# A change to a kernel

A Trainium2 kernel in Tile. Each change is traced through the code before it is run; then its result is given, and at the end why.

## The inputs

From the reference program:

~~~python
D_MODEL = 1024
BATCH = 1
SEQ = 1024
DEPTH = 1
GRID_W = 64
NA_WIDTH = D_MODEL // 2
NA_HEADS = 8
NA_HEAD_DIM = NA_WIDTH // NA_HEADS
WIN_ROWS_MAX = 8
WIN_COLS = 16
POOL_WIDTH = D_MODEL - NA_WIDTH
POOL_WINDOWS = (2, 4, 8, 16)
POOL_GROUPS = len(POOL_WINDOWS)
POOL_GROUP_DIM = POOL_WIDTH // POOL_GROUPS
MIX_WIDTH = NA_WIDTH + POOL_WIDTH
IN_WIDTH = 3 * NA_WIDTH + POOL_WIDTH
D_FF = -(-8 * D_MODEL // (3 * 256)) * 256
EPS = 1e-6
kernel_name = "hybrid_neighbourhood_attn_multiscale_pool_block"
_drawn_inputs = setup_inputs
def setup_inputs(seed: int = 0) -> dict:
    key = jax.random.key(seed)
    ks = jax.random.split(key, 14)
    f32 = jnp.float32
    nrm = lambda k, shape, fan_in: jax.random.normal(k, shape, f32) * fan_in ** -0.5
    gain = lambda k, shape: 1.0 + 0.02 * jax.random.normal(k, shape, f32)
    return {
        "x": jax.random.normal(ks[0], (BATCH, SEQ, D_MODEL), f32),
        "norm1_g": gain(ks[1], (DEPTH, D_MODEL)),
        "w_in": nrm(ks[2], (DEPTH, D_MODEL, IN_WIDTH), D_MODEL),
        "q_norm_g": gain(ks[3], (DEPTH, NA_HEAD_DIM)),
        "k_norm_g": gain(ks[4], (DEPTH, NA_HEAD_DIM)),
        "rpb": 0.1 * jax.random.normal(ks[5], (DEPTH, NA_HEADS, 2 * WIN_ROWS_MAX - 1, 2 * WIN_COLS - 1), f32),
        "w_pool": nrm(ks[6], (DEPTH, POOL_GROUPS, POOL_GROUP_DIM, POOL_GROUP_DIM), POOL_GROUP_DIM),
        "pool_scale": gain(ks[7], (DEPTH, POOL_WIDTH)),
        "w_out": nrm(ks[8], (DEPTH, MIX_WIDTH, D_MODEL), MIX_WIDTH),
        "norm2_g": gain(ks[9], (DEPTH, D_MODEL)),
        "w_gate": nrm(ks[10], (DEPTH, D_MODEL, D_FF), D_MODEL),
        "w_up": nrm(ks[11], (DEPTH, D_MODEL, D_FF), D_MODEL),
        "w_down": nrm(ks[12], (DEPTH, D_FF, D_MODEL), D_FF),
    }
def setup_inputs(seed=0):
    import zlib
    import numpy as np
    out = dict(_drawn_inputs(seed))
    spreads = {}
    factors = {'norm1_g': 4.401,
     'q_norm_g': 8.0,
     'k_norm_g': 8.0,
     'rpb': 17.868,
     'pool_scale': 4.978,
     'norm2_g': 12.57}
    for name, (base, spread) in spreads.items():
        noise = np.random.default_rng([zlib.crc32(name.encode()), seed]).standard_normal(out[name].shape)
        drawn = base * np.exp(spread * noise) if base else spread * noise
        out[name] = __import__('jax').numpy.asarray(drawn.astype(out[name].dtype))
    for name, factor in factors.items():
        out[name] = (out[name] * factor).astype(out[name].dtype)
    return out
~~~

## The kernel

This version passes the check below. Parts that the changes do not touch are left out, as marked.

~~~python
from contextlib import ExitStack
import concourse.bass as bass
import concourse.tile as tile
from concourse import mybir
from concourse._compat import with_exitstack
from concourse.masks import make_identity
F32 = mybir.dt.float32
F32R = mybir.dt.float32r
AF = mybir.ActivationFunctionType
ALU = mybir.AluOpType
AX = mybir.AxisListType
PSUM = bass.MemoryType.PSUM
P = 128
DM = 1024
T = 1024
KC = DM // P
NT = T // P
NPAIR = 4
HD = 64
DFF = 2816
NFC = DFF // P
EPS = 1e-6
NEG = -1.0e30
BIG = 3.0e38
CG0 = [0, 1, 3, 4]
COLPAT = [0, 1, 1, 2]
QR = [[0, 1], [0, 1, 2], [1, 2, 3], [2, 3]]
RQ = [[0, 1], [0, 1, 2], [1, 2, 3], [2, 3]]
BCOL = [0, 256, 256, 640]
BW = 896
LAG = 2
KE = 2
W0 = 42
KSS = 6
WARM = 17
CYC = [3, 3, 3, 4, 4, 4, 4, 4, 4, 4, 4, 5, 5, 5, 4, 4]
R0 = 22
FIRST = [3, 3, 4, 4, 4, 4, 4, 4, 4, 4, 4]
CYC3 = CYC
WCYC = [1] + [2] * 10 + [3]
POOL_W = [2, 4, 8, 16]
DGROUPS = [3, 4, 4]
NPF = NFC // 2
EARLY = 4
RING = 8
SLOTS = 45
@with_exitstack
def hybrid_block(ctx, tc, xT, xt, w1, wu, rpbx, wpool, wout, wgu, wd, g2, sm, out):
    nc = tc.nc
    cp = ctx.enter_context(tc.tile_pool(name="cp", bufs=1))
    sp = ctx.enter_context(tc.tile_pool(name="sp", bufs=SLOTS))
    tq = ctx.enter_context(tc.tile_pool(name="tq", bufs=3))
    mmp = ctx.enter_context(tc.tile_pool(name="mmp", bufs=4, space=PSUM))
    ssp = ctx.enter_context(tc.tile_pool(name="ssp", bufs=1, space=PSUM))
    ptp = ctx.enter_context(tc.tile_pool(name="ptp", bufs=2, space=PSUM))
    pop = ctx.enter_context(tc.tile_pool(name="pop", bufs=1, space=PSUM))
    def slot(dt, name, shape=None):
        return sp.tile(shape or [P, 1024], dt, tag="t4", name=name)
    def touch(a):
        nc.gpsimd.memset(a.bitcast(F32)[:, 0:1], 0.0)
    def bank(pool, name):
        return pool.tile([P, 512], F32, tag="b", name=name)
    sm_sb = cp.tile([P, 14], F32, name="sm_sb")
    g1_sb, psc_sb, gqk = sm_sb[:, 0:8], sm_sb[:, 8:12], sm_sb[:, 12:14]
    qscale = cp.tile([P, 1], F32, name="qscale")
    ident = cp.tile([P, P], F32, name="ident")
    make_identity(nc, ident)
    vx = cp.tile([P, NT], F32, name="vx")
    evx = cp.tile([P, NT], F32, name="evx")
    rstd = cp.tile([P, NT], F32, name="rstd")
    pin = pin_act = pin_dve = False
    def mm(*a, **k):
        i = nc.tensor.matmul(*a, **k)
        if pin:
            tc.keep_in_program_order(i)
    def tr(*a):
        i = nc.tensor.transpose(*a)
        if pin:
            tc.keep_in_program_order(i)
    def rsqrt(pool, y, v, n, nm):
        a = pool.tile([P, n], F32, name=f"rsq_{nm}", tag=f"rsq{n}")
        keep(nc.scalar.activation(a, v, AF.Ln))
        keep(nc.scalar.activation(y, a, AF.Exp, scale=-0.5))
        keepd(nc.vector.tensor_tensor(out=a, in0=y, in1=y, op=ALU.mult))
        keepd(nc.vector.scalar_tensor_tensor(out=a, in0=a, scalar=-0.5, in1=v, op0=ALU.mult, op1=ALU.mult))
        keepd(nc.vector.scalar_tensor_tensor(out=y, in0=a, scalar=1.5, in1=y, op0=ALU.add, op1=ALU.mult))
    def keep(i):
        if pin_act:
            tc.keep_in_program_order(i)
    def keepd(i):
        if pin_dve:
            tc.keep_in_program_order(i)
    def split(h, l, src):
        keep(nc.scalar.copy(h, src))
        keepd(nc.vector.tensor_tensor(out=l, in0=src, in1=h.bitcast(F32), op=ALU.subtract))
    raws = {}
    def fetch(key, src, shape, mk=None):
        name = "raw_" + "_".join(str(i) for i in key)
        raws[key] = mk(name) if mk else slot(F32, name, shape)
        nc.sync.dma_start(out=raws[key], in_=src)
    def cook(key, h, l):
        split(h, l, raws.pop(key))
    def mm3(ps, lh, ll, rh, rl, start, stop):
        mm(ps, lh, rh, start=start, stop=False)
        mm(ps, lh, rl, start=False, stop=False)
        mm(ps, ll, rh, start=False, stop=stop)
    xh, xl = [], []
    wp_h, wp_l = {}, {}
    def fetch_w1(p, kk):
        fetch(("w1", p, kk), w1[p, :, 2 * kk : 2 * kk + 2, :], [P, 2, 384])
    def fetch_first():
        w = slot(F32, "raw_w1_0_0", [P, 2, 384])
        x = slot(F32, "raw_x_0")
        raws["w1", 0, 0], raws["x", 0] = w, x
        nc.sync.dma_start(out=x[:, :512], in_=xT[0][:, :512])
        nc.sync.dma_start(out=w[:, 0], in_=w1[0, :, 0, :])
        nc.scalar.dma_start(out=sm_sb, in_=sm)
        nc.sync.dma_start(out=x[:, 512:], in_=xT[0][:, 512:])
        nc.sync.dma_start(out=w[:, 1], in_=w1[0, :, 1, :])
# ... lines 120 to 133 left out
    def cook_w1(p, kk):
        for _ in cook_w1_(p, kk):
            pass
    acc = None
    def cook_x_(k):
        nonlocal acc
# ... lines 140 to 143 left out
        for c in range(0, T, n):
            cs = slice(c, c + n)
            keep(nc.scalar.activation(h[:, cs], raw[:, cs], AF.Copy, scale=g1_sb[:, k : k + 1]))
            nc.vector.scalar_tensor_tensor(
# ... lines 148 to 151 left out
                op0=ALU.mult,
                op1=ALU.subtract,
            )
            yield
        sq = slot(F32, f"xsq_{k}")
        nc.scalar.activation(sq, raw, AF.Square)
        if k:
            m = 512 if k == KC - 1 else 0
            nc.gpsimd.tensor_tensor(out=acc[:, m:], in0=acc[:, m:], in1=sq[:, m:], op=ALU.add)
            if m:
                nc.vector.tensor_tensor(out=acc[:, :m], in0=acc[:, :m], in1=sq[:, :m], op=ALU.add)
# ... lines 163 to 166 left out
    def cook_x(k):
        for _ in cook_x_(k):
            pass
    kT, qT, vn, vs = {}, {}, {}, {}
    def proj_mm(p, t, ps, k):
        mm3(
            ps[:, :384],
            xh[k][:, t * P : t * P + P],
            xl[k][:, t * P : t * P + P],
            wp_h[p, k],
            wp_l[p, k],
            k == 0,
            k == KC - 1,
        )
    def proj_pass(p, t, ps, k, i):
        ts_ = slice(t * P, t * P + P)
        mm(
            ps[:, :384],
            (xl if i == 2 else xh)[k][:, ts_],
            (wp_l if i == 1 else wp_h)[p, k],
            start=k == 0 and i == 0,
            stop=k == KC - 1 and i == 2,
        )
    def proj_alloc(p):
        qf = slot(F32, f"qf_{p}")
        kh = slot(F32R, f"kh_{p}")
        kl = slot(F32R, f"kl_{p}")
        vnh = slot(F32R, f"vnh_{p}", [P, NT, P])
        vnl = slot(F32R, f"vnl_{p}", [P, NT, P])
        kT[p], qT[p], vn[p] = (kh, kl), qf, (vnh, vnl)
        for a in (qf, kh, kl, vnh[:, 0], vnl[:, 0]):
            touch(a)
    qks = {}
    y8s = {}
    def proj_stats(p, tt, pss, mid=None):
        v8 = tq.tile([P, 8], F32, name=f"v8_{p}_{tt}", tag="v8")
        y8 = tq.tile([P, 8], F32, name=f"y8_{p}_{tt}", tag="y8")
        y8s[p, tt] = y8
        for i, ps in enumerate(pss):
            t = 2 * tt + i
            sq = tq.tile([P, 256], F32, name=f"sq_{p}_{t}", tag="sq", bufs=2)
            keep(nc.scalar.activation(sq, ps[:, :256], AF.Square))
            s4 = tq.tile([P, 4], F32, name=f"s4_{p}_{t}", tag="s4")
            keepd(
                nc.vector.tensor_reduce(
                    out=s4, in_=sq.rearrange("p (h d) -> p h d", d=HD), axis=AX.X, op=ALU.add
                )
            )
            keepd(
                nc.vector.tensor_scalar(
                    out=v8[:, 4 * i : 4 * i + 4],
                    in0=s4,
                    scalar1=1.0 / HD,
                    scalar2=evx[:, t : t + 1],
# ... lines 221 to 223 left out
            )
        if mid:
            mid(p, tt, pss)
        rsqrt(tq, y8, v8, 8, f"q{p}_{tt}")
    def proj_norm(p, tt, pss):
        y8 = y8s.pop((p, tt))
        qk = []
        for i, ps in enumerate(pss):
            qn = tq.tile([P, 256], F32, name=f"qn_{p}_{2 * tt + i}", tag="qn", bufs=4)
# ... lines 233 to 242 left out
    def proj_vals(p, tt, pss):
        vnh, vnl = vn[p]
        for i, ps in enumerate(pss):
            t = 2 * tt + i
            keep(nc.scalar.activation(vnh[:, t, :], ps[:, 256:384], AF.Copy, scale=rstd[:, t : t + 1]))
            keepd(
                nc.vector.scalar_tensor_tensor(
# ... lines 250 to 253 left out
                    op0=ALU.mult,
                    op1=ALU.subtract,
                )
            )
    def proj_evac_a(p, tt, pss):
        proj_stats(p, tt, pss)
        proj_norm(p, tt, pss)
        proj_vals(p, tt, pss)
    def proj_evac_b(p, tt, pool=ptp):
        (kh, kl), qf = kT[p], qT[p]
        qk = qks.pop((p, tt))
        pt = bank(pool, f"qkt_{p}_{tt}")
        for s in range(2):
            for i in range(2):
                tr(
                    pt[:, s * 256 + i * P : s * 256 + i * P + P], qk[i][:, s * P : s * P + P], ident
                )
        c = slice(tt * 256, tt * 256 + 256)
        keep(nc.scalar.activation(qf[:, c], pt[:, 0:256], AF.Copy, scale=qscale))
        split(kh[:, c], kl[:, c], pt[:, 256:512])
    def proj_shift(p):
        vs[p] = tuple(slot(F32R, f"vs{n}_{p}", [P, 2, 4, P]) for n in "hl")
        for nat, sh in zip(vn[p], vs[p]):
            n4 = nat.bitcast(F32).rearrange("p (r c) n -> p r c n", c=2)
            s4 = sh.bitcast(F32)
            nc.sync.dma_start(out=s4[0:96, 0], in_=n4[32:128, :, 0, :])
            nc.sync.dma_start(out=s4[96:128, 0], in_=n4[0:32, :, 1, :])
            nc.sync.dma_start(out=s4[0:32, 1], in_=n4[96:128, :, 0, :])
            nc.sync.dma_start(out=s4[32:128, 1], in_=n4[0:96, :, 1, :])
    mixf = {}
    wps = []
    def u_pool(up, hook):
        ones = up.tile([P, P], F32, name="ones", bufs=1)
        nc.gpsimd.memset(ones, 1.0)
        edge = up.tile([P, 4, 16], F32, name="edge", bufs=1)
        for g, w in enumerate(POOL_W):
            h = w // 2
            for t in range(h):
                nc.gpsimd.memset(edge[:, g, t : t + 1], w / float(t + h))
            for t in range(1, h):
                nc.gpsimd.memset(edge[:, g, 8 + t : 9 + t], w / float(w - t))
        rb = slot(F32, "rstd_bc")
        for half in range(2):
            ps = bank(ssp, f"rb_{half}")
            dg = up.tile([P, 4, P], F32, name=f"dg_{half}", tag="dg", bufs=1)
            for i in range(4):
                t = 4 * half + i
                nc.vector.tensor_scalar(
                    out=dg[:, i], in0=ident, scalar1=rstd[:, t : t + 1], scalar2=None, op0=ALU.mult
                )
            mm(ps, ones, dg.rearrange("p i n -> p (i n)"), start=True, stop=True)
            nc.vector.tensor_copy(rb[:, half * 512 : half * 512 + 512], ps)
        us = {}
        def u_mm(g):
            wh, wl = wus[g]
            u = up.tile([P, T + 32], F32, name=f"u_{g}", tag="u")
            us[g] = u
            nc.gpsimd.memset(u[:, 0:16], 0.0)
            nc.gpsimd.memset(u[:, T + 16 : T + 32], 0.0)
            uv = u[:, 16 : 16 + T].rearrange("p (r k c e) -> p r c k e", r=4, k=4, c=8)
            rv = rb.rearrange("p (r c k e) -> p r c k e", r=4, c=8, k=4)
            for half in range(2):
# ... lines 316 to 320 left out
                for i in range(2):
                    R = 2 * half + i
# ... lines 323 to 325 left out
        def u_win(g):
# ... lines 327 to 331 left out
            while step < w:
                nx = up.tile([P, T + 32], F32, name=f"pw_{g}_{step}", tag="pw")
# ... lines 334 to 357 left out
            nc.vector.scalar_tensor_tensor(
                out=d, in0=cur[:, o : o + T], scalar=1.0 / w, in1=u[:, o : o + T], op0=ALU.mult, op1=ALU.subtract
            )
            split(dh, dl, d)
# ... lines 362 to 387 left out
    def fetch_wu(g):
        fetch(("wu", g), wu[g], [P, KC, P])
    def cook_wu(g):
        wus[g] = (slot(F32R, f"wuh_{g}", [P, KC, P]), slot(F32R, f"wul_{g}", [P, KC, P]))
        cook(("wu", g), *wus[g])
    sq_ = ExitStack()
    qp = sq_.enter_context(tc.tile_pool(name="qp", bufs=1))
    qbd = []
    for i in range(2):
        pair = []
        for s in "hl":
            q_ = qp.tile([P, 4, 2, 64], F32R, name=f"qbd{s}{i}")
            nc.gpsimd.memset(q_.bitcast(F32), 0.0)
            pair.append(q_)
        qbd.append(pair)
    su = ExitStack()
    up = su.enter_context(tc.tile_pool(name="up", bufs=2))
    fetch_first()
    warm = slot(F32R, "warm", [P, 256])
    nc.vector.memset(warm.bitcast(F32), 0.0)
    ps = bank(ptp, "warm_ps")
    for _ in range(WARM):
# ... lines 410 to 419 left out
    for i in range(4):
# ... lines 421 to 423 left out
        else:
            g = cook_w1_(0, 0)
            next(g)
            for _ in cook_x_(0):
                next(g, None)
        cook_x(2 * i + 1)
    pin_act = False
    one1 = up.tile([P, 1], F32, name="one1", bufs=1)
    nc.gpsimd.memset(one1, 1.0)
    fetch_wu(1)
    proj_alloc(0)
# ... lines 435 to 438 left out
    for k in range(KC):
# ... lines 440 to 454 left out
        if k == KSS:
            nc.vector.tensor_scalar(
                out=vx, in0=ss_ps, scalar1=1.0 / DM, scalar2=EPS, op0=ALU.mult, op1=ALU.add
            )
            nc.vector.tensor_scalar(out=evx, in0=vx, scalar1=EPS, scalar2=None, op0=ALU.mult)
            rsqrt(tq, rstd, vx, NT, "x")
            nc.vector.scalar_tensor_tensor(
                out=qscale, in0=gqk[:, 0:1], scalar=-(HD**-0.5), in1=gqk[:, 1:2], op0=ALU.mult, op1=ALU.mult
            )
    pin_act = pin_dve = True
    def pair(tt):
        pss = pj[2 * tt : 2 * tt + 2]
        proj_stats(0, tt, pss, proj_vals)
        proj_norm(0, tt, pss)
    def turn(tt):
        proj_evac_b(0, tt, (mmp, mmp, pop, ptp)[tt])
# ... lines 471 to 485 left out
    cook(("wp",), *wps)
    u_win = u_pool(up, lambda: turn(3))
    def attn_alloc(p):
        mf = slot(F32, f"mixf_{p}")
        mixf[p] = mf
        touch(mf)
        proj_shift(p)
    nbs = {}
    def load_bias(p, b):
        if b == 2:
            nbs[p, 2] = nbs[p, 1]
            return
        nb = ap.tile([P, BW], F32, name=f"nb_{p}_{b}", tag="nb", bufs=2)
        nc.sync.dma_start(out=nb, in_=rpbx[p, COLPAT[b]])
        nc.gpsimd.tensor_scalar(out=nb, in0=nb, scalar1=-1.0, scalar2=1.0, op0=ALU.mult, op1=ALU.mult)
        nbs[p, b] = nb
    def spread_q(p, b):
        qv = qT[p].rearrange("p (q b i) -> p q b i", q=4, b=4)
        bh, bl = qbd[b % 2]
        for qs in (slice(0, 2), slice(2, 4)):
            for j in range(2):
                pr = slice(64 * j, 64 * j + 64)
                nc.scalar.copy(bh[pr, qs, j, :], qv[pr, qs, b, :])
                nc.gpsimd.tensor_tensor(
                    out=bl[pr, qs, j, :],
                    in0=qv[pr, qs, b, :],
                    in1=bh[pr, qs, j, :].bitcast(F32),
                    op=ALU.subtract,
                )
    units = [(p, b, Q) for p in range(NPAIR) for b in range(4) for Q in range(4)]
    es, pos = {}, {}
    def scores(p, b, Q):
# ... lines 518 to 521 left out
        rs = QR[Q]
        n = len(rs) * P
        ps = bank(ssp, f"s_{p}_{b}_{Q}")
        rsl = slice(rs[0], rs[-1] + 1)
# ... lines 526 to 534 left out
        e = tp.tile([P, 384], F32, name=f"e_{p}_{b}_{Q}", tag="e", bufs=4)
        m = tp.tile([P, 1], F32, name=f"m_{p}_{b}_{Q}", tag="m")
        nc.vector.tensor_tensor_reduce(
# ... lines 538 to 543 left out
            op1=ALU.min,
            accum_out=m,
        )
        sm = tp.tile([P, 1], F32, name=f"sm_{p}_{b}_{Q}", tag="sm")
        nc.scalar.activation(e[:, :n], e[:, :n], AF.Exp, bias=m, scale=-1.0, accum_out=sm)
        r = tp.tile([P, 1], F32, name=f"r_{p}_{b}_{Q}", tag="r")
        nc.vector.reciprocal(r, sm)
        nc.gpsimd.tensor_scalar(
            out=e[:, :n], in0=e[:, :n], scalar1=r, scalar2=1.0, op0=ALU.mult, op1=ALU.mult
        )
        es[p, b, Q] = e
    def transposes(p, b, Q):
        e = es.pop((p, b, Q))
        rs = QR[Q]
        n = len(rs) * P
        pt = bank(ptp, f"pt_{p}_{b}_{Q}")
        for i in range(len(rs)):
            tr(pt[:, i * P : i * P + P], e[:, i * P : i * P + P], ident)
        at = [0, 1, 4, 7][Q]
        sel = slice(at, at + 2 * len(rs) - 1, 2)
        split(pthl[0][:, sel, :], pthl[1][:, sel, :], pt[:, :n].rearrange("p (r i) -> p r i", i=P))
    def values(p, b, R):
# ... lines 566 to 568 left out
        q0 = RQ[R][0]
        nq = len(RQ[R])
        if b == 0 or b == 3:
            vh, vl = (a[:, 2 * R + (b == 3), :] for a in vn[p])
# ... lines 573 to 586 left out
    def step(u):
        if u < len(units):
            p, b, Q = units[u]
            if b == 0 and Q == 0:
                attn_alloc(p)
            nxt = units[u + 4 - Q] if u + 4 - Q < len(units) else None
            if nxt and Q == 1:
                load_bias(*nxt[:2])
            if nxt and Q == 2:
                spread_q(*nxt[:2])
            scores(p, b, Q)
        if 0 <= u - LAG < len(units):
            transposes(*units[u - LAG])
        if 0 <= u - LAG - 1 < len(units):
            p, b, Q = units[u - LAG - 1]
            for R in ((), (0,), (1,), (2, 3))[Q]:
                values(p, b, R)
    late = []
    def flush():
        while late:
            proj_evac_b(late.pop(), 3)
# ... lines 608 to 651 left out
    def alloc_mix(cs, hfs=(0, 1)):
        if len(cs) == 2:
            for hf in hfs:
                for nm in range(2):
                    s_ = slot(F32R, f"mx_{cs[0]}_{hf}_{nm}", [P, 2, 512])
                    for i, c in enumerate(cs):
                        mix[c, hf, nm] = s_[:, i]
        else:
            for nm in range(2):
                s_ = slot(F32R, f"mx_{cs[0]}_{nm}")
                for hf in range(2):
                    mix[cs[0], hf, nm] = s_[:, 512 * hf : 512 * hf + 512]
    def split_mix(c, hf, eh=nc.scalar, el=nc.gpsimd):
        src = mixf[c][:, 512 * hf : 512 * hf + 512]
        h, l = mix[c, hf, 0], mix[c, hf, 1]
        if eh is nc.scalar:
            eh.copy(h, src)
        else:
            eh.tensor_copy(h, src)
        el.tensor_tensor(out=l, in0=src, in1=h.bitcast(F32), op=ALU.subtract)
    def first_mix(cs):
        alloc_mix(cs, (0,))
        split_mix(cs[0], 0, nc.gpsimd, nc.vector)
        split_mix(cs[1], 0, nc.scalar, nc.vector)
    def first_wo(kk):
# ... lines 677 to 690 left out
    def fetch_wo(c2, nh):
        fetch(("wo", c2, nh), wout[c2, nh], [P, 2, 512])
    def cook_wo(c2, nh):
        ts_ = [slot(F32R, f"wo_{c2}_{nh}_{nm}", [P, 2, 512]) for nm in range(2)]
        raw = raws.pop(("wo", c2, nh))
        for i in range(2):
            split(ts_[0][:, i], ts_[1][:, i], raw[:, i])
        for i in range(2):
            for nm in range(2):
                wo[2 * c2 + i, nh, nm] = ts_[nm][:, i]
    def w_out(t, nh, cs, n):
        ps = bank(mmp, f"pw_{t}_{nh}_{n}")
        ns = slice(nh * 512, nh * 512 + 512)
        ts_ = slice(t % 4 * P, t % 4 * P + P)
        hf = t // 4
        for i, c in enumerate(cs):
            mm3(
                ps,
                mix[c, hf, 0][:, ts_],
                mix[c, hf, 1][:, ts_],
                wo[c, nh, 0],
                wo[c, nh, 1],
                i == 0,
                i == len(cs) - 1,
            )
            yield
        nc.vector.tensor_tensor(out=x2[t][:, ns], in0=ps, in1=x2[t][:, ns], op=ALU.add)
    six = (4, 5, 6, 7, 0, 1)
    eight = six + (2, 3)
    x2 = []
    def g_dense():
        for p in range(1, 4):
            yield from g_proj(p)
        for cs in ((4, 5), (6, 7), (0, 1)):
            alloc_mix(cs, (1,))
        x2.extend(slot(F32, f"x2_{t}") for t in range(NT))
        for t in range(4):
            nc.sync.dma_start(out=x2[t], in_=xt[t])
        yield "wo"
        gs = [w_out(t, 0, six, 0) for t in range(3)]
        for i in range(len(six)):
            for g in gs:
                next(g)
                yield
        for g in gs:
            next(g, None)
        for c2 in (2, 3):
            fetch_wo(c2, 1)
# ... lines 739 to 742 left out
        cook_wo(0, 1)
        for c2 in (1,):
            fetch_wo(c2, 0)
            fetch_wo(c2, 1)
        for t in range(4):
            for i, _ in enumerate(w_out(t, 1, six, 0)):
                if i % 3 == 2 and t < 3:
                    split_mix(six[2 * t + i // 3], 1, nc.scalar, (nc.gpsimd, nc.vector)[i // 3])
                yield
            nc.sync.dma_start(out=x2[4 + t], in_=xt[4 + t])
            if t == 1:
                cook_wo(1, 0)
                alloc_mix((2,))
                split_mix(2, 0)
            if t == 2:
                cook_wo(1, 1)
                split_mix(2, 1)
        for t in (4, 5):
            gs[t - 4] = w_out(t, 0, eight, 2)
            for _ in six:
                next(gs[t - 4])
                yield
        tail.extend(gs[:2])
    tail = []
    def run(n):
        for _ in range(n):
            if next(dense, "end") in ("wo", "end"):
                return True
        return False
    dense = g_dense()
    pin = True
    run(R0)
    u_win(3)
    su.close()
    sa = ExitStack()
    ap = sa.enter_context(tc.tile_pool(name="ap", bufs=1))
    tp = sa.enter_context(tc.tile_pool(name="tp", bufs=3))
    pthl = [ap.tile([P, 10, P], F32R, name=f"pt_{h}") for h in "hl"]
    load_bias(0, 0)
    spread_q(0, 0)
    for u in range(len(units) + LAG + 1):
        if u % 16 == 14:
            flush()
        step(u)
        if u < 11:
            run(FIRST[u])
        elif u < 43:
            run((CYC if u < 27 else CYC3)[(u - 11) % 16])
        elif u == 43:
            run(1000)
        elif u > W0:
            run(WCYC[min(u - W0 - 1, len(WCYC) - 1)])
    run(1000)
    pin = False
    sa.close()
    sq_.close()
    alloc_mix((3,))
    for hf in range(2):
        split_mix(3, hf)
    for t in range(4):
        for nh in range(2):
            for _ in w_out(t, nh, (2, 3), 1):
                pass
    for g in tail:
        for _ in g:
            pass
    rg = ctx.enter_context(tc.tile_pool(name="rg", bufs=RING))
    dp = ctx.enter_context(tc.tile_pool(name="dp", bufs=1, space=bass.MemoryType.DRAM))
    x2d = [dp.tile([P, DM], F32, name=f"x2d_{t}") for t in range(NT)]
    gsd = [dp.tile([7, P, 512], F32, name=f"gsd_{f}") for f in range(NPF)]
    g2b = slot(F32, "g2b")
    nc.sync.dma_start(out=g2b, in_=g2.to_broadcast([P, DM]))
    banks2 = (ptp, ptp, pop)
    nbk = 0
    ACTO = {}
    h2 = {}
    def act_op(o):
        ACTO[o] = [
            [slot(F32R, f"b{o}_{q}_{nm}", [P, 2, 512]) for nm in "hl"] for q in range(2)
        ]
    def turn_op(o, tt, srcs):
        nonlocal nbk
        ts_ = slice(tt % 2 * 256, tt % 2 * 256 + 256)
        for q in range(2):
            pt = bank(banks2[nbk % 3], f"ht_{o}_{tt}_{q}")
            nbk += 1
            for s in range(2):
                for i in range(2):
                    k = 2 * q + s
                    tr(
                        pt[:, s * 256 + i * P : s * 256 + i * P + P], srcs[i][:, k * P : k * P + P], ident
                    )
            hi, lo = ACTO[o][q]
            split(hi[:, :, ts_], lo[:, :, ts_], pt.rearrange("p (s n) -> p s n", s=2))
    def norm2(tt):
        v = tq.tile([P, 2], F32, name=f"v2_{tt}", tag="v2")
        y = tq.tile([P, 2], F32, name=f"y2_{tt}", tag="y2")
        for i in range(2):
            t = 2 * tt + i
            h2[t] = slot(F32, f"h2_{t}")
            ss = tq.tile([P, 1], F32, name=f"s2_{t}", tag="s2")
            nc.scalar.activation(h2[t], x2[t], AF.Square, accum_out=ss)
            nc.vector.tensor_scalar(
                out=v[:, i : i + 1], in0=ss, scalar1=1.0 / DM, scalar2=EPS, op0=ALU.mult, op1=ALU.add
            )
        rsqrt(tq, y, v, 2, f"h{tt}")
        for i in range(2):
            t = 2 * tt + i
            nc.vector.scalar_tensor_tensor(
                out=h2[t], in0=x2[t], scalar=y[:, i : i + 1], in1=g2b, op0=ALU.mult, op1=ALU.mult
            )
            nc.scalar.dma_start(out=x2d[t], in_=x2[t])
        if tt < 2:
            for o, j in (("11", 0), ("21", 1)):
                turn_op(o, tt, [h2[2 * tt + i][:, 512 * j : 512 * j + 512] for i in range(2)])
            return
        t2 = slot(F32, f"t2_{tt}", [P, 2, 512])
        lows, highs = [], []
        for i in range(2):
            t = 2 * tt + i
            a, b_ = h2.pop(t - 4), h2.pop(t)
            a0, a1, b0, b1 = a[:, :512], a[:, 512:], b_[:, :512], b_[:, 512:]
            nc.vector.tensor_tensor(out=a0, in0=b0, in1=a0, op=ALU.subtract)
            nc.vector.tensor_tensor(out=t2[:, i], in0=b1, in1=a0, op=ALU.subtract)
            nc.gpsimd.tensor_tensor(out=b0, in0=b1, in1=b0, op=ALU.subtract)
            nc.gpsimd.tensor_tensor(out=a1, in0=a1, in1=t2[:, i], op=ALU.subtract)
            lows.append((a0, a1))
            highs.append((b0, b1))
        src = {
            "t2": [t2[:, 0], t2[:, 1]],
            "t3": [h[0] for h in highs],
            "t1": [h[0] for h in lows],
            "22": [h[1] for h in highs],
            "t4": [h[1] for h in lows],
        }
        for o in src:
            turn_op(o, tt - 2, src[o])
    MF = [(m, f) for f in range(NPF) for m in range(2)]
    raww, sums, wop = {}, {}, {}
    def fetch_w(i):
        m, f = MF[i]
        raww[i] = []
        for j in range(2):
            r = slot(F32, f"raw_{'gu'[m]}_{f}_{j}", [P, 2, 512])
            nc.sync.dma_start(out=r, in_=wgu[m, f, j])
            raww[i].append(r)
    def sum_w(i):
        m, f = MF[i]
        r0, r1 = raww[i]
        sa = slot(F32, f"sa_{m}_{f}", [P, 2, 512])
        sb = slot(F32, f"sb_{m}_{f}", [P, 2, 512])
        s1, s4, s2, s3 = sb[:, 0], sb[:, 1], sa[:, 0], sa[:, 1]
        tt = nc.gpsimd.tensor_tensor
        tt(out=s1, in0=r0[:, 1], in1=r1[:, 1], op=ALU.add)
        tt(out=s2, in0=s1, in1=r0[:, 0], op=ALU.subtract)
        tt(out=s3, in0=r0[:, 0], in1=r0[:, 1], op=ALU.subtract)
        tt(out=s4, in0=r1[:, 0], in1=s2, op=ALU.subtract)
        sums[i] = {
            "11": r0[:, 0], "12": r1[:, 0], "22": r1[:, 1], "s1": s1, "s2": s2, "s3": s3, "s4": s4
        }
    def cook_w(i, o):
        w = rg.tile([P, 2, 512], F32R, tag="w", name=f"w_{i}_{o}")
        wop[i, o] = w
        split(w[:, 0], w[:, 1], sums[i][o])
    def product(i, ps, wo_, bo, chain, parts=range(4)):
        w = wop.pop((i, wo_))
        for k in range(4):
            h, l = ACTO[bo][k // 2]
            sl = slice(k * P, k * P + P)
            ops = ((w[:, 0, sl], h[:, k % 2]), (w[:, 0, sl], l[:, k % 2]), (w[:, 1, sl], h[:, k % 2]))
            for n, (x, y) in enumerate(ops):
                mm(
                    ps,
                    x,
                    y,
                    start=k == n == 0 and not chain,
                    stop=k == 3 and n == 2,
                    skip_group_check=chain,
                )
    res = {}
    def new_res(i):
        m, f = MF[i]
        res[i] = [slot(F32, f"{'gu'[m]}r_{f}_{c}", [P, 2, 512]) for c in range(2)]
    def add(out, ps, b_):
        nc.vector.tensor_tensor(out=out, in0=ps, in1=b_, op=ALU.add)
    def settle(i, c, l, src):
        if i % 2 == 0:
            nc.scalar.activation(res[i][c][:, l], src, AF.Silu)
        else:
            g = res[i - 1][c][:, l]
            eng = nc.vector if c == l == 0 else nc.gpsimd
            eng.tensor_tensor(out=res[i][c][:, l], in0=src, in1=g, op=ALU.mult)
    def first(i, ps):
        new_res(i)
        product(i, ps, "11", "11", False)
        nc.scalar.copy(res[i][0][:, 1], ps)
    def second(i, ps):
        product(i, ps, "12", "21", True)
        settle(i, 0, 0, ps)
    def rest(i, y, z, w, mid=None):
        a, b_ = res[i]
        u2, u3 = a[:, 1], b_[:, 1]
        ps = bank(y, f"y_{i}")
        product(i, ps, "s2", "t2", False)
        add(u2, ps, u2)
        pz = bank(z, f"z_{i}")
        product(i, pz, "s3", "t3", False)
        add(u3, pz, u2)
        pw = bank(w, f"w_{i}")
        product(i, pw, "s1", "t1", False)
        add(u3, pw, u3)
        settle(i, 1, 1, u3)
        if mid:
            mid()
        product(i, pz, "22", "t4", True)
        add(b_[:, 0], pz, u2)
        settle(i, 1, 0, b_[:, 0])
        product(i, pw, "s4", "22", True)
        add(u2, pw, u2)
        settle(i, 0, 1, u2)
    def park(i):
        f = MF[i][1]
        a, b_ = res[i]
        sa = slot(F32, f"ga_{f}", [P, 2, 512])
        sb = slot(F32, f"gb_{f}", [P, 2, 512])
        tt = nc.gpsimd.tensor_tensor
        tt(out=sa[:, 0], in0=a[:, 1], in1=b_[:, 1], op=ALU.add)
        tt(out=sa[:, 1], in0=sa[:, 0], in1=a[:, 0], op=ALU.subtract)
        tt(out=sb[:, 0], in0=a[:, 0], in1=a[:, 1], op=ALU.subtract)
        tt(out=sb[:, 1], in0=b_[:, 0], in1=sa[:, 1], op=ALU.subtract)
        d = gsd[f].rearrange("o p n -> p o n")
        nc.gpsimd.dma_start(out=d[:, 0:1], in_=a[:, 0:1])
        nc.gpsimd.dma_start(out=d[:, 1:3], in_=b_)
        nc.gpsimd.dma_start(out=d[:, 3:5], in_=sa)
        nc.gpsimd.dma_start(out=d[:, 5:7], in_=sb)
        del res[i], res[i - 1]
    OPS = ("11", "s2", "s3", "s1", "12", "22", "s4")
    for o in ("11", "21"):
        act_op(o)
    norm2(0)
    norm2(1)
    for i in range(EARLY):
        fetch_w(i)
        sum_w(i)
    for i in range(2):
        cook_w(i, "11")
        cook_w(i, "12")
    for nh in range(2):
        for t in range(6 - 2 * nh, 8):
            for _ in w_out(t, nh, eight, 2):
                pass
    for i in range(2, EARLY):
        cook_w(i, "11")
        cook_w(i, "12")
    for o in ("t2", "t3", "t1", "22", "t4"):
        act_op(o)
    norm2(2)
    norm2(3)
    xs = [bank(mmp, f"x_{i}") for i in range(EARLY)]
    for i in range(EARLY):
        first(i, xs[i])
    for i in range(EARLY):
        second(i, xs[i])
    ring = (mmp, mmp, ssp, mmp, mmp)
    nrk = 0
    for i in range(EARLY):
        for o in ("s2", "s3", "s1", "22", "s4"):
            cook_w(i, o)
        three = []
        for _ in range(3):
            three.append(ring[nrk % 5])
            nrk += 1
        rest(i, *three)
        if i % 2:
            park(i)
    sets = ((mmp, mmp, mmp, mmp), (ptp, ssp, ptp, pop))
    for i in range(EARLY, len(MF)):
        fetch_w(i)
        sum_w(i)
        for o in OPS:
            cook_w(i, o)
        x, *yzw = sets[i % 2]
        ps = bank(x, f"x_{i}")
        first(i, ps)
        rest(i, *yzw, mid=lambda: second(i, ps))
        if i % 2:
            park(i)
    u2t = [slot(F32, f"u2_{c}", [P, 2, 512]) for c in range(2)]
    U2 = [u2t[c // 2][:, c % 2] for c in range(4)]
    def quad(c, i, l):
        return x2[c + 4 * i][:, 512 * l : 512 * l + 512]
    f0 = 0
    for gi, gn in enumerate(DGROUPS):
        last = gi == len(DGROUPS) - 1
        halves = [(f0 + n, min(2, gn - n)) for n in range(0, gn, 2)]
        wq = {}
        def quads(*qs):
            for q in qs:
                r, cc = int(q[0]) - 1, int(q[1]) - 1
                wq[q] = []
                for p0, n in halves:
                    w = slot(F32, f"raw_d_{q}_{p0}", [P, 2, 512])
                    nc.sync.dma_start(out=w[:, :n], in_=wd[r, cc, :, p0 : p0 + n])
                    wq[q].append(w[:, :n])
        def block_sums():
            for nm in ("t1", "t2", "t4"):
                wq[nm] = [slot(F32, f"d{nm}_{p0}", [P, 2, 512])[:, :n] for p0, n in halves]
            sub = lambda o, a, b_: nc.gpsimd.tensor_tensor(out=o, in0=a, in1=b_, op=ALU.subtract)
            wq["t3"] = wq["12"]
            for o, a, b_ in (
                ("t1", "12", "11"), ("t2", "22", "t1"), ("t3", "22", "12"), ("t4", "21", "t2")
            ):
                for x in range(len(halves)):
                    sub(wq[o][x], wq[a][x], wq[b_][x])
        def load(o, bo):
            out = []
            for x, (p0, n) in enumerate(halves):
                r = slot(F32, f"raw_a{o}_{p0}", [P, 2, 512])
                for y in range(n):
                    nc.sync.dma_start(out=r[:, y], in_=gsd[p0 + y][o])
                a = [slot(F32R, f"a{o}_{p0}_{nm}", [P, 2, 512])[:, :n] for nm in "hl"]
                b_ = [
                    rg.tile([P, 2, 512], F32R, tag="w", name=f"db{bo}_{p0}_{nm}")[:, :n] for nm in "hl"
                ]
                split(*a, r[:, :n])
                split(*b_, wq[bo][x])
                out += [(*(z[:, y] for z in a), *(z[:, y] for z in b_)) for y in range(n)]
            return out
        def down(ps, c, ops, chain, n0=0, n1=512):
            sl = slice(c * P, c * P + P)
            for y, (ah, al, bh, bl) in enumerate(ops):
                three = ((ah, bh), (ah, bl), (al, bh))
                for n, (a, b_) in enumerate(three):
                    mm(
                        ps,
                        a[:, sl],
                        b_[:, n0:n1],
                        start=y == n == 0 and not chain,
                        stop=y == gn - 1 and n == 2,
                        skip_group_check=chain,
                    )
        def ship(c, i, l, n0=0, n1=512):
            t = c + 4 * i
            ns = slice(512 * l + n0, 512 * l + n1)
            nc.sync.dma_start(out=out[t][:, ns], in_=x2[t][:, ns])
        A, B = sets
        pin = last
        pa = [bank(A[c], f"pa_{gi}_{c}") for c in range(4)]
        quads("11")
        ops = load(0, "11")
        quads("21")
        ops2 = load(1, "21")
        quads("12", "22")
        block_sums()
        if gi == 0:
            for t in range(NT):
                x2[t] = slot(F32, f"x2r_{t}")
                nc.sync.dma_start(out=x2[t], in_=x2d[t])
        for c in range(4):
            down(pa[c], c, ops, False)
# ... lines 1103 to 1112 left out
        for c in range(4):
# ... lines 1114 to 1116 left out
            if last:
                for i, l in ((1, 1), (1, 0), (0, 1)):
                    q = quad(c, i, l)
                    nc.gpsimd.tensor_tensor(out=q, in0=q, in1=U2[c], op=ALU.add)
        pa = [bank(A[c], f"pc_{gi}_{c}") for c in range(4)]
        ops = load(5, "t3")
# ... lines 1123 to 1139 left out
        for c in range(4):
            step_ = 256 if last and c == 3 else 512
            for n0 in range(0, 512, step_):
                n1 = n0 + step_
# ... lines 1144 to 1149 left out
def _tau(a):
    return a.reshape(4, 4, 8, 8, -1).transpose(0, 2, 1, 3, 4).reshape(T, -1)
def _bias_layout(np, rpb):
# ... lines 1153 to 1157 left out
    for b, pat in ((0, 0), (1, 1), (3, 2)):
        for Q in (0, 1, 3):
            rs = QR[Q]
            n = np.arange(len(rs) * P)
            key_row = (rs[0] + n // P) * 4 + n // 8 % 4
            key_col = (CG0[b] + n // 32 % 4) * 8 + n % 8
            row, col = 4 * Q + rq, 16 * b + 8 * cg + c8
            r0, c0 = np.clip(row - 4, 0, 8)[:, None], np.clip(col - 8, 0, 48)[:, None]
            ok = (key_row >= r0) & (key_row < r0 + 8) & (key_col >= c0) & (key_col < c0 + 16)
            ri = np.where(ok, key_row - row[:, None] + 7, 15)
            ci = np.where(ok, key_col - col[:, None] + 15, 31)
            for pr in range(NPAIR):
                out[pr, pat, :, BCOL[Q] : BCOL[Q] + n.size] = pad[(2 * pr + j)[:, None], ri, ci]
    return out
def kernel(
    x, norm1_g, w_in, q_norm_g, k_norm_g, rpb, w_pool, pool_scale, w_out, norm2_g, w_gate, w_up, w_down
):
# ... lines 1175 to 1181 left out
    wu = w[:, :, 3].transpose(2, 1, 0, 3)
    col = lambda a: np.asarray(a)[0].reshape(2, 4, P, NFC // 2, 2, P).transpose(3, 0, 2, 4, 1, 5)
    small = [np.asarray(norm1_g)[0].reshape(KC, P), np.asarray(pool_scale)[0].reshape(4, P)]
    small += [np.tile(np.asarray(g)[0], 2)[None] for g in (q_norm_g, k_norm_g)]
# ... lines 1186 to 1199 left out
    args = [
        nc.dram_tensor(f"in_{n}", a.shape, mybir.dt.from_np(a.dtype), kind="ExternalInput").ap()
        for n, a in arrays.items()
    ]
    out = nc.dram_tensor("out_x", (NT, P, DM), F32, kind="ExternalOutput").ap()
# ... lines 1205 to 1213 left out
~~~

## The check

Each version is built for the chip and then run in the instruction-level simulator with its race detector on. The run must end, and the outputs must be finite and agree with the reference within bounds. A version can fail by a data race, a semaphore race, a deadlock, NaN or inf, wrong values, a read of memory that it has not written, or a refusal by the build. The simulator fills memory that was never written with NaN and refuses most reads of bytes that still belong to an earlier tile. Tile gives a tile its slot at its first write; tiles of one tag take their slots in the order in which the code first writes them, while other ready work may be reordered; a deadlock over slots is found when the kernel is built.

## Change 1, to the kernel above

~~~diff
--- before.py
+++ after.py
@@ -42,14 +42,15 @@
 DGROUPS = [3, 4, 4]
 NPF = NFC // 2
 EARLY = 4
-RING = 8
+RING = 10
 SLOTS = 45
 @with_exitstack
 def hybrid_block(ctx, tc, xT, xt, w1, wu, rpbx, wpool, wout, wgu, wd, g2, sm, out):
     nc = tc.nc
     cp = ctx.enter_context(tc.tile_pool(name="cp", bufs=1))
     sp = ctx.enter_context(tc.tile_pool(name="sp", bufs=SLOTS))
-    tq = ctx.enter_context(tc.tile_pool(name="tq", bufs=3))
+    tq_ = ExitStack()
+    tq = tq_.enter_context(tc.tile_pool(name="tq", bufs=3))
     mmp = ctx.enter_context(tc.tile_pool(name="mmp", bufs=4, space=PSUM))
     ssp = ctx.enter_context(tc.tile_pool(name="ssp", bufs=1, space=PSUM))
     ptp = ctx.enter_context(tc.tile_pool(name="ptp", bufs=2, space=PSUM))
@@ -806,12 +807,15 @@
     for g in tail:
         for _ in g:
             pass
+    tq_.close()
+    sm2 = ctx.enter_context(tc.tile_pool(name="sm2", bufs=3))
     rg = ctx.enter_context(tc.tile_pool(name="rg", bufs=RING))
     dp = ctx.enter_context(tc.tile_pool(name="dp", bufs=1, space=bass.MemoryType.DRAM))
     x2d = [dp.tile([P, DM], F32, name=f"x2d_{t}") for t in range(NT)]
     gsd = [dp.tile([7, P, 512], F32, name=f"gsd_{f}") for f in range(NPF)]
     g2b = slot(F32, "g2b")
     nc.sync.dma_start(out=g2b, in_=g2.to_broadcast([P, DM]))
+    junk = slot(F32, "junk")
     banks2 = (ptp, ptp, pop)
     nbk = 0
     ACTO = {}
@@ -835,23 +839,23 @@
             hi, lo = ACTO[o][q]
             split(hi[:, :, ts_], lo[:, :, ts_], pt.rearrange("p (s n) -> p s n", s=2))
     def norm2(tt):
-        v = tq.tile([P, 2], F32, name=f"v2_{tt}", tag="v2")
-        y = tq.tile([P, 2], F32, name=f"y2_{tt}", tag="y2")
+        v = sm2.tile([P, 2], F32, name=f"v2_{tt}", tag="v2")
+        y = sm2.tile([P, 2], F32, name=f"y2_{tt}", tag="y2")
         for i in range(2):
             t = 2 * tt + i
-            h2[t] = slot(F32, f"h2_{t}")
-            ss = tq.tile([P, 1], F32, name=f"s2_{t}", tag="s2")
-            nc.scalar.activation(h2[t], x2[t], AF.Square, accum_out=ss)
+            ss = sm2.tile([P, 1], F32, name=f"s2_{t}", tag="s2")
+            nc.scalar.dma_start(out=x2d[t], in_=x2[t])
+            nc.scalar.activation(junk, x2[t], AF.Square, accum_out=ss)
             nc.vector.tensor_scalar(
                 out=v[:, i : i + 1], in0=ss, scalar1=1.0 / DM, scalar2=EPS, op0=ALU.mult, op1=ALU.add
             )
-        rsqrt(tq, y, v, 2, f"h{tt}")
+        rsqrt(sm2, y, v, 2, f"h{tt}")
         for i in range(2):
             t = 2 * tt + i
+            h2[t] = x2[t]
             nc.vector.scalar_tensor_tensor(
                 out=h2[t], in0=x2[t], scalar=y[:, i : i + 1], in1=g2b, op0=ALU.mult, op1=ALU.mult
             )
-            nc.scalar.dma_start(out=x2d[t], in_=x2[t])
         if tt < 2:
             for o, j in (("11", 0), ("21", 1)):
                 turn_op(o, tt, [h2[2 * tt + i][:, 512 * j : 512 * j + 512] for i in range(2)])
@@ -886,23 +890,24 @@
             r = slot(F32, f"raw_{'gu'[m]}_{f}_{j}", [P, 2, 512])
             nc.sync.dma_start(out=r, in_=wgu[m, f, j])
             raww[i].append(r)
+        (r0, r1) = raww[i]
+        sums[i] = {"11": r0[:, 0], "12": r1[:, 0], "22": r1[:, 1], "s3": r0[:, 1], "s4": r1[:, 0]}
     def sum_w(i):
         m, f = MF[i]
         r0, r1 = raww[i]
         sa = slot(F32, f"sa_{m}_{f}", [P, 2, 512])
-        sb = slot(F32, f"sb_{m}_{f}", [P, 2, 512])
-        s1, s4, s2, s3 = sb[:, 0], sb[:, 1], sa[:, 0], sa[:, 1]
+        s1, s2 = sa[:, 0], sa[:, 1]
         tt = nc.gpsimd.tensor_tensor
         tt(out=s1, in0=r0[:, 1], in1=r1[:, 1], op=ALU.add)
         tt(out=s2, in0=s1, in1=r0[:, 0], op=ALU.subtract)
-        tt(out=s3, in0=r0[:, 0], in1=r0[:, 1], op=ALU.subtract)
-        tt(out=s4, in0=r1[:, 0], in1=s2, op=ALU.subtract)
-        sums[i] = {
-            "11": r0[:, 0], "12": r1[:, 0], "22": r1[:, 1], "s1": s1, "s2": s2, "s3": s3, "s4": s4
-        }
+        tt(out=r0[:, 1], in0=r0[:, 0], in1=r0[:, 1], op=ALU.subtract)
+        sums[i]["s1"], sums[i]["s2"] = s1, s2
     def cook_w(i, o):
-        w = rg.tile([P, 2, 512], F32R, tag="w", name=f"w_{i}_{o}")
+        w = slot(F32R, f"w_{i}_{o}", [P, 2, 512])
         wop[i, o] = w
+        if o == "s4":
+            x = sums[i]["12"]
+            nc.gpsimd.tensor_tensor(out=x, in0=x, in1=sums[i]["s2"], op=ALU.subtract)
         split(w[:, 0], w[:, 1], sums[i][o])
     def product(i, ps, wo_, bo, chain, parts=range(4)):
         w = wop.pop((i, wo_))
@@ -922,7 +927,9 @@
     res = {}
     def new_res(i):
         m, f = MF[i]
-        res[i] = [slot(F32, f"{'gu'[m]}r_{f}_{c}", [P, 2, 512]) for c in range(2)]
+        res[i] = [
+            rg.tile([P, 2, 512], F32, tag="w", name=f"{'gu'[m]}r_{f}_{c}") for c in range(2)
+        ]
     def add(out, ps, b_):
         nc.vector.tensor_tensor(out=out, in0=ps, in1=b_, op=ALU.add)
     def settle(i, c, l, src):
@@ -939,32 +946,37 @@
     def second(i, ps):
         product(i, ps, "12", "21", True)
         settle(i, 0, 0, ps)
-    def rest(i, y, z, w, mid=None):
+    def rest(i, y, z, w, after, mid=None):
         a, b_ = res[i]
         u2, u3 = a[:, 1], b_[:, 1]
         ps = bank(y, f"y_{i}")
         product(i, ps, "s2", "t2", False)
+        after("s2")
         add(u2, ps, u2)
         pz = bank(z, f"z_{i}")
         product(i, pz, "s3", "t3", False)
+        after("s3")
         add(u3, pz, u2)
         pw = bank(w, f"w_{i}")
         product(i, pw, "s1", "t1", False)
+        after("s1")
         add(u3, pw, u3)
         settle(i, 1, 1, u3)
         if mid:
             mid()
+            after("12")
         product(i, pz, "22", "t4", True)
+        after("22")
         add(b_[:, 0], pz, u2)
         settle(i, 1, 0, b_[:, 0])
         product(i, pw, "s4", "22", True)
+        after("s4")
         add(u2, pw, u2)
         settle(i, 0, 1, u2)
     def park(i):
         f = MF[i][1]
         a, b_ = res[i]
-        sa = slot(F32, f"ga_{f}", [P, 2, 512])
-        sb = slot(F32, f"gb_{f}", [P, 2, 512])
+        sa, sb = res[i - 1]
         tt = nc.gpsimd.tensor_tensor
         tt(out=sa[:, 0], in0=a[:, 1], in1=b_[:, 1], op=ALU.add)
         tt(out=sa[:, 1], in0=sa[:, 0], in1=a[:, 0], op=ALU.subtract)
@@ -976,55 +988,71 @@
         nc.gpsimd.dma_start(out=d[:, 3:5], in_=sa)
         nc.gpsimd.dma_start(out=d[:, 5:7], in_=sb)
         del res[i], res[i - 1]
-    OPS = ("11", "s2", "s3", "s1", "12", "22", "s4")
     for o in ("11", "21"):
         act_op(o)
     norm2(0)
     norm2(1)
-    for i in range(EARLY):
+    for i in range(2):
         fetch_w(i)
-        sum_w(i)
-    for i in range(2):
         cook_w(i, "11")
         cook_w(i, "12")
+        sum_w(i)
     for nh in range(2):
         for t in range(6 - 2 * nh, 8):
             for _ in w_out(t, nh, eight, 2):
                 pass
-    for i in range(2, EARLY):
-        cook_w(i, "11")
-        cook_w(i, "12")
     for o in ("t2", "t3", "t1", "22", "t4"):
         act_op(o)
     norm2(2)
     norm2(3)
     xs = [bank(mmp, f"x_{i}") for i in range(EARLY)]
     for i in range(EARLY):
+        if i == 2:
+            for j in range(2, EARLY):
+                fetch_w(j)
+                cook_w(j, "11")
+                cook_w(j, "12")
+                sum_w(j)
         first(i, xs[i])
-    for i in range(EARLY):
-        second(i, xs[i])
+        if i % 2:
+            for j in (i - 1, i):
+                second(j, xs[j])
     ring = (mmp, mmp, ssp, mmp, mmp)
     nrk = 0
+    LATE = ("s2", "s3", "s1", "22", "s4")
+    for o in LATE:
+        cook_w(0, o)
     for i in range(EARLY):
-        for o in ("s2", "s3", "s1", "22", "s4"):
-            cook_w(i, o)
+        if i + 2 >= EARLY:
+            fetch_w(i + 2)
+            sum_w(i + 2)
         three = []
         for _ in range(3):
             three.append(ring[nrk % 5])
             nrk += 1
-        rest(i, *three)
+        nxt = i + 1
+        def after(o):
+            cook_w(nxt, o)
+            if nxt == EARLY and o == "s2":
+                cook_w(nxt, "11")
+            if nxt == EARLY and o == "s1":
+                cook_w(nxt, "12")
+        rest(i, *three, after)
         if i % 2:
             park(i)
     sets = ((mmp, mmp, mmp, mmp), (ptp, ssp, ptp, pop))
     for i in range(EARLY, len(MF)):
-        fetch_w(i)
-        sum_w(i)
-        for o in OPS:
-            cook_w(i, o)
+        if i + 2 < len(MF):
+            fetch_w(i + 2)
+            sum_w(i + 2)
+        def after(o):
+            if i + 1 < len(MF):
+                cook_w(i + 1, o)
         x, *yzw = sets[i % 2]
         ps = bank(x, f"x_{i}")
         first(i, ps)
-        rest(i, *yzw, mid=lambda: second(i, ps))
+        after("11")
+        rest(i, *yzw, after, mid=lambda: second(i, ps))
         if i % 2:
             park(i)
     u2t = [slot(F32, f"u2_{c}", [P, 2, 512]) for c in range(2)]
~~~

### Trace

1. Hunks in order.
 - RING goes from 8 to 10, and `tq` gets its own ExitStack `tq_`.
 - `tq_.close()` comes before `rg`; pool `sm2` and t4 tile `junk` are new.
 - `norm2`: small tiles move to `sm2`, Square goes to `junk`, `h2[t] = x2[t]` is scaled in place, and the x2d DMA moves ahead of that.
 - `fetch_w`/`sum_w`: `sb` is gone; s3 goes into r0[:,1], and s4 is formed later in r1[:,0] by `cook_w`.
 - The w tiles move from `rg` to t4; `res` moves from t4 to `rg` tag "w".
 - `rest` gains `after`; `park` reuses `res[i-1]` for sa and sb.
 - The early loops and the main loop are reordered so that weights are cooked one product ahead.

2. Does `tq` have a user after its close? The printed users are `proj_stats`, `proj_norm` and `rsqrt(tq, ...)`, all reached from `turn`, `flush` or `dense`. `run(1000)` drains dense before `sa.close()`. `norm2` now passes `sm2` everywhere. Of the SBUF pools opened after `tq`, `up`, `ap`/`tp` and `qp` are closed by then, so `tq` is the innermost SBUF pool still open; only PSUM pools opened after it remain. Nothing printed uses `tq` late.

3. Space in the tail, in bytes per partition.
 - sp: 45*4096 = 184320. cp: 64+32+512+96 = 704 with 32 B padding. sm2: four tags (v2, y2, s2, rsq2) * 3 * 32 = 384. rg: 40960. Total 226368.
 - Before: 184320+704+32768 plus tq (sq 2048, qn 4096, small tags about 770), about 224700. That already exceeds the 208 KiB the Trainium skill calls usable, so this build does not apply that figure; the active size it states is 224 KiB = 229376.
 - The new sum is 3008 below that. It fits by this count, with some risk from unseen cp tiles.

4. In-place `h2`. `nc.scalar.dma_start(out=x2d[t], in_=x2[t])` and the Square both read x2[t] before `scalar_tensor_tensor(out=h2[t], in0=x2[t], ...)` writes it, and Tile orders that write after the DMA read. Is any x2 value needed later? norm2(0) and norm2(1) touch x2[0..3], whose `(2, 3)` w_outs come earlier in the code. The w_outs still pending write x2[4..7], before norm2(2) and norm2(3). The down phase rebinds x2 to `x2r_` tiles loaded from x2d. The transposes for "11" and "21" read x2[0..3] before norm2(2) overwrites halves of them. These are ordinary tracked WAR dependencies, so the values match.

5. `junk` is rewritten by eight Squares on one engine, and only the `accum_out` is consumed. That is a tracked WAW on written bytes.

6. Weight algebra, for i=0: s1 = r0[:,1]+r1[:,1], s2 = s1-r0[:,0], then r0[:,1] = r0[:,0]-r0[:,1], which is the old s3. s1 has read r0[:,1] first. s4 = r1[:,0]-s2 is formed inside `cook_w(i, "s4")`, so it needs "12" cooked before.
 - i=0..3: "12" is cooked beside "11".
 - i=4: in rest(3) the callbacks run s2 (plus "11"), s3, s1 (plus "12"), 22, s4.
 - i=5..21: `after("12")` follows `mid()`, ahead of `after("s4")`.
 The "22" half r1[:,1] is never altered. The order holds for all 22.

7. Are names defined before use? `sums[i]` appears in `fetch_w`, and s1/s2 in `sum_w`. fetch_w(4) runs at early i=2 and fetch_w(5) at i=3; main i=4 fetches 6; i=19 fetches 21; i=20 and 21 fetch none. At i=21 `after` does nothing. `nxt` is read only during its own iteration. Each `wop` key is cooked once and popped once: for i=4 all seven exist before `first(4)`.

8. `rg` ring of 10. The a-tiles are first written in `first`, the b-tiles in `rest`: a0..a3, b0..b3, eight tiles before park(3). Parks free four at a time, and the pair 4,5 needs four. No park waits on a later rg tile. In the down phase load(0) and load(1) take four each, 8 of 10.

9. t4 slots at norm2. Could 45 slots lock? Remaining w_outs need no new t4 tile, so the mix and wo tiles can drain. Then x2 8, g2b and junk 2, act "11"/"21" 8, and weights 0 and 1: raw 4, w 4, sa 2, making 28. t2_2 makes 29, and five act groups of 4 would make 49.
 - Up to group "22" the sum is 29+16 = 45, which is reachable.
 - Before "t4": t2_2 frees after its transposes and the a1 subtraction; x2[4] and x2[5] free after the "22" transposes; junk and g2b free once norm2(3)'s Square and scaling run, which need only existing x2[6], x2[7].
 That gives five freed for four needed. first and second of 0 and 1 may also run, needing only act 11/21, freeing four more. After "t4", x2[0] and x2[1] free for t2_3. No cycle.

10. t4 slots in the early weights. With act at 28 and raw 4 plus sa 2 for 0 and 1, the w tiles of 0 and 1 go after their first/second: 34. Weights 2 and 3 add 5 each: 44. Their w tiles free after first/second: 40. LATE for i=0 adds five: 45 exactly, and r0 frees once s3 is cooked, then sa and r1. In rest(0) each cook of w_1 follows a product that frees a w_0. Peak is within 45.

11. Main loop at i=10: act 28, w_10 seven, raw and sa of 11 three, of 12 three: 41. `after("11")` comes after `first` has consumed w_10_11, so the count stays near 41. At i=21 it only falls.

12. PSUM in the reordered early part. x_0..x_3 sit in four mmp banks; `second(j)` now follows first(1) and first(3). Each chain adds into its own bank, `nc.scalar.copy(res[i][0][:, 1], ps)` being the tracked read between. The Trainium skill says that hardware allows a synchronised mid-group read, and first_mm clears only its own bank; here `first` also ends its product with stop=True before the copy reads the bank. rest(0) takes its first mmp bank once x_0 is settled. settle(1) reads res[0], whose Silu is issued in second(0).

13. `park`: sa and sb are res[i-1], i.e. the gate values. Each settle(i) has multiplied by its gate quarter in `rest` or `second` before `park` writes there. All four quarters of sa/sb are written before the DMAs, and a/b_ are read only. GpSimd operands are all SBUF, since only `c == l == 0` passes PSUM and goes to vector.

14. Operands: w stays F32R with `split` writing both halves; `res` is F32 of equal 4096 bytes in the shared tag. Lines left out of `g_dense`, `proj_stats` and the down phase were not seen; nothing printed there depends on the moved names.

15. Weighing: the algebra, names and slot counts close. The riskiest new access is the in-place s4 over r1[:,0], closed by "12" always being cooked first. The remaining doubts are the slot squeeze at act "t4" and the 3008-byte space margin. The forecast is a pass.

Verdict before the run: it passes the check (chance of passing: 80 in 100).

### Result

The version passed the check. It also gave the right result on a Trainium2 chip.

## Why change 1 passed

A near version deadlocked:

~~~text
DeadlockException: Deadlock detected!
Tile h2_6_4556 (needed by I-4558, InstActivation from kernel.py::844) is waiting for a slot of tag 't4' of pool 'sp' (bufs=45); all of that tag's slots are held by b11_0_h_4119, b11_0_l_4120, b11_1_h_4121, b11_1_l_4122, b21_0_h_4123, b21_0_l_4124, b21_1_h_4125, b21_1_l_4126, b22_0_h_4447, b22_0_l_4448, b22_1_h_4449, b22_1_l_4450, bt1_0_h_4443, bt1_0_l_4444, bt1_1_h_4445, bt1_1_l_4446, bt2_0_h_4435, bt2_0_l_4436, bt2_1_h_4437, bt2_1_l_4438, bt3_0_h_4439, bt3_0_l_4440, bt3_1_h_4441, bt3_1_l_4442, bt4_0_h_4451, bt4_0_l_4452, bt4_1_h_4453, bt4_1_l_4454, g2b_4117, h2_2_4177, h2_3_4181, raw_g_0_0_42 [cut]
[cut]
~~~

From that version to this one (the hunks that bear on the fault; 6 others are left out):

~~~diff
--- before.py
+++ after.py
@@ -813,4 +816,5 @@
     g2b = slot(F32, "g2b")
     nc.sync.dma_start(out=g2b, in_=g2.to_broadcast([P, DM]))
+    junk = slot(F32, "junk")
     banks2 = (ptp, ptp, pop)
     nbk = 0
@@ -836,21 +840,21 @@
             split(hi[:, :, ts_], lo[:, :, ts_], pt.rearrange("p (s n) -> p s n", s=2))
     def norm2(tt):
-        v = tq.tile([P, 2], F32, name=f"v2_{tt}", tag="v2")
-        y = tq.tile([P, 2], F32, name=f"y2_{tt}", tag="y2")
+        v = sm2.tile([P, 2], F32, name=f"v2_{tt}", tag="v2")
+        y = sm2.tile([P, 2], F32, name=f"y2_{tt}", tag="y2")
         for i in range(2):
             t = 2 * tt + i
-            h2[t] = slot(F32, f"h2_{t}")
-            ss = tq.tile([P, 1], F32, name=f"s2_{t}", tag="s2")
-            nc.scalar.activation(h2[t], x2[t], AF.Square, accum_out=ss)
+            ss = sm2.tile([P, 1], F32, name=f"s2_{t}", tag="s2")
+            nc.scalar.dma_start(out=x2d[t], in_=x2[t])
+            nc.scalar.activation(junk, x2[t], AF.Square, accum_out=ss)
             nc.vector.tensor_scalar(
                 out=v[:, i : i + 1], in0=ss, scalar1=1.0 / DM, scalar2=EPS, op0=ALU.mult, op1=ALU.add
             )
-        rsqrt(tq, y, v, 2, f"h{tt}")
+        rsqrt(sm2, y, v, 2, f"h{tt}")
         for i in range(2):
             t = 2 * tt + i
+            h2[t] = x2[t]
             nc.vector.scalar_tensor_tensor(
                 out=h2[t], in0=x2[t], scalar=y[:, i : i + 1], in1=g2b, op0=ALU.mult, op1=ALU.mult
             )
-            nc.scalar.dma_start(out=x2d[t], in_=x2[t])
         if tt < 2:
             for o, j in (("11", 0), ("21", 1)):
@@ -979,22 +989,17 @@
         nc.gpsimd.dma_start(out=d[:, 5:7], in_=sb)
         del res[i], res[i - 1]
-    OPS = ("11", "s2", "s3", "s1", "12", "22", "s4")
     for o in ("11", "21"):
         act_op(o)
     norm2(0)
     norm2(1)
-    for i in range(EARLY):
+    for i in range(2):
         fetch_w(i)
-        sum_w(i)
-    for i in range(2):
         cook_w(i, "11")
         cook_w(i, "12")
+        sum_w(i)
     for nh in range(2):
         for t in range(6 - 2 * nh, 8):
             for _ in w_out(t, nh, eight, 2):
                 pass
-    for i in range(2, EARLY):
-        cook_w(i, "11")
-        cook_w(i, "12")
     for o in ("t2", "t3", "t1", "22", "t4"):
         act_op(o)
@@ -1003,40 +1008,50 @@
     xs = [bank(mmp, f"x_{i}") for i in range(EARLY)]
     for i in range(EARLY):
+        if i == 2:
+            for j in range(2, EARLY):
+                fetch_w(j)
+                cook_w(j, "11")
+                cook_w(j, "12")
+                sum_w(j)
         first(i, xs[i])
-    for i in range(EARLY):
-        second(i, xs[i])
+        if i % 2:
+            for j in (i - 1, i):
+                second(j, xs[j])
     ring = (mmp, mmp, ssp, mmp, mmp)
     nrk = 0
+    LATE = ("s2", "s3", "s1", "22", "s4")
+    for o in LATE:
+        cook_w(0, o)
     for i in range(EARLY):
-        for o in ("s2", "s3", "s1", "22", "s4"):
-            cook_w(i, o)
+        if i + 2 >= EARLY:
+            fetch_w(i + 2)
+            sum_w(i + 2)
         three = []
         for _ in range(3):
             three.append(ring[nrk % 5])
             nrk += 1
-        rest(i, *three)
+        nxt = i + 1
+        def after(o):
+            cook_w(nxt, o)
+            if nxt == EARLY and o == "s2":
+                cook_w(nxt, "11")
+            if nxt == EARLY and o == "s1":
+                cook_w(nxt, "12")
+        rest(i, *three, after)
         if i % 2:
             park(i)
     sets = ((mmp, mmp, mmp, mmp), (ptp, ssp, ptp, pop))
-    AHEAD = 2
-    for i in range(EARLY, EARLY + AHEAD):
-        fetch_w(i)
-        sum_w(i)
-    for o in OPS:
-        cook_w(EARLY, o)
     for i in range(EARLY, len(MF)):
-        if i + AHEAD < len(MF):
-            fetch_w(i + AHEAD)
-            sum_w(i + AHEAD)
+        if i + 2 < len(MF):
+            fetch_w(i + 2)
+            sum_w(i + 2)
+        def after(o):
+            if i + 1 < len(MF):
+                cook_w(i + 1, o)
         x, *yzw = sets[i % 2]
         ps = bank(x, f"x_{i}")
         first(i, ps)
-        if i + 1 < len(MF):
-            for o in OPS[:4]:
-                cook_w(i + 1, o)
-        rest(i, *yzw, mid=lambda: second(i, ps))
-        if i + 1 < len(MF):
-            for o in OPS[4:]:
-                cook_w(i + 1, o)
+        after("11")
+        rest(i, *yzw, after, mid=lambda: second(i, ps))
         if i % 2:
             park(i)
~~~

The risk is the `t4` ring of 45 slots at `norm2(3)`. All 28 operand tiles stay held there, because products read them through the later weights; `turn_op` fills half of each per call, and `norm2(3)` supplies the second half of the 20 that are not `11` or `21`.

In the near version, the Square needed a new tile, `h2[t] = slot(F32, f"h2_{t}")`. The message has `h2_6` waiting while those 28 tiles, `g2b`, `h2_2`, `h2_3` and `raw_g_0_0` hold slots; the rest is cut. Likely the others are `x2[6]` and `x2[7]`, the eight raws and the four `sa` tiles of four early weights: 28+1+2+2+8+4 = 45. Its `cook_w` is not printed; if it takes `t4` tiles as here, those raws could not drain, since the late cooks' tiles come after `h2_6` in the tag's first-write order.

This version removes both causes. `h2[t] = x2[t]` scales in place, and the Square goes to the already written `junk`. Weights 2 and 3 are fetched only after `norm2(3)`. The worst count there is 28 operands, `g2b` and `junk`, `x2[2]`, `x2[3]`, `x2[6]`, `x2[7]`, ten tiles of weights 0 and 1, and `t2_3`: 45. That fits without freeing anything else. The in-place write is safe because the copy to `x2d` and the Square read `x2[t]` first, and Tile orders that write after them.

The rule on first-write order is from the stated check; the wait and the named holders are the message's, and the rest of the cycle is inferred.

The trace in hindsight. The forecast was right. Step 9 decided it: 28 tiles, then 29, 49 wanted, with five freed for the four needed, and the Square and scaling of `norm2(3)` needing no new `t4` tile; its `t2_3` comes after. Step 10 covers the later fetch of weights 2 and 3 and also recounts correctly to 45.

Step 2 is false in "all reached from `turn`, `flush` or `dense`": `rsqrt(tq, rstd, vx, NT, "x")` runs directly in the `k == KSS` branch, and `pair` calls `proj_stats` and `proj_norm`. Both still precede `tq_.close()`, so its finding stands. Step 4 is loose: of `x2[0..3]`, `norm2(2)` rewrites only `x2[0]` and `x2[1]`, and `norm2(3)` rewrites `x2[2]` and `x2[3]`; the order it relies on holds.

The result settles both doubts of step 15: no slot deadlock, and the build accepted the space that step 3 put 3008 bytes under 224 KiB. Step 14 rested partly on left-out lines.

To carry over. When a tile ring is nearly full, count the slots held at each point where a new first write is needed before held tiles can be released. Check whether reusing an existing tile, or fetching later, keeps that count within the ring.
